# A change to a kernel

A Trainium2 kernel in Tile. Each change is traced through the code before it is run; then its result is given, and at the end why.

## The inputs

From the reference program:

~~~python
D_MODEL = 1024
BATCH = 1
SEQ = 512
DEPTH = 2
A_HEADS = 16
A_KV_HEADS = 4
A_HEAD_DIM = 64
A_REP = A_HEADS // A_KV_HEADS
IDX_HEADS = 8
IDX_DIM = 64
IDX_TOPK_MAX = 256
Q_BLOCK = 128
A_Q = A_HEADS * A_HEAD_DIM
A_KV = A_KV_HEADS * A_HEAD_DIM
A_IN = A_Q + 2 * A_KV + IDX_HEADS * IDX_DIM + IDX_DIM + IDX_HEADS
A_SPLITS = (A_Q, A_Q + A_KV, A_Q + 2 * A_KV, A_Q + 2 * A_KV + IDX_HEADS * IDX_DIM,
            A_Q + 2 * A_KV + IDX_HEADS * IDX_DIM + IDX_DIM)
B_HEADS = 4
B_DK = D_MODEL // 2 // B_HEADS
B_DV = D_MODEL // B_HEADS
B_GATE_RANK = 16
B_GATE_TAU = 16.0
B_CHUNK = 64
B_QK = B_HEADS * B_DK
B_V = B_HEADS * B_DV
B_IN = 2 * B_QK + 2 * B_V + B_GATE_RANK
B_SPLITS = (B_QK, 2 * B_QK, 2 * B_QK + B_V, 2 * B_QK + 2 * B_V)
D_FF = 4 * D_MODEL
ROPE_THETA = 500000.0
ROT_DIM = A_HEAD_DIM // 4
LN_EPS = 1e-5
RMS_EPS = 1e-6
DN_ALPHA = (2 * DEPTH) ** 0.25
DN_BETA = (8 * DEPTH) ** -0.25
N_A_LAYERS = (DEPTH + 1) // 2
N_B_LAYERS = DEPTH // 2
DEPTH_2 = 1
def setup_inputs(seed=0):
    out = dict(first_inputs(seed))
    for name, value in second_inputs(seed + 1).items():
        if name != "x":
            out[name + "_2"] = value
    return out
def setup_inputs(seed=0):
    import zlib
    import numpy as np
    out = dict(_drawn_inputs(seed))
    spreads = {}
    factors = {'b_b_a': 5.668,
     'b_g_norm': 8.0,
     'norm_mix_g_2': 8.0,
     'q_norm_g_2': 8.0,
     'k_norm_g_2': 8.0,
     'conv_b_2': 200.0,
     'mlstm_norm_g_2': 31.79,
     'norm_ffn_g_2': 11.503,
     'final_norm_g_2': 22.954}
    for name, (base, spread) in spreads.items():
        noise = np.random.default_rng([zlib.crc32(name.encode()), seed]).standard_normal(out[name].shape)
        drawn = base * np.exp(spread * noise) if base else spread * noise
        out[name] = jnp.asarray(drawn.astype(out[name].dtype))
    for name, factor in factors.items():
        out[name] = (out[name] * factor).astype(out[name].dtype)
    return out
~~~

## The kernel

This version passes the check below. Parts that the changes do not touch are left out, as marked.

~~~python
from contextlib import ExitStack, contextmanager
import numpy as np
import concourse.bass as bass
import concourse.tile as tile
from concourse import mybir
from concourse.masks import make_identity
from concourse._compat import with_exitstack
F32 = mybir.dt.float32
F32R = mybir.dt.float32r
I32 = mybir.dt.int32
AF = mybir.ActivationFunctionType
ALU = mybir.AluOpType
AX = mybir.AxisListType
PSUM = bass.MemoryType.PSUM
P = 128
S = 512
NT = S // P
D = 1024
KB = D // P
ALPHA = 4.0 ** 0.25
NEG = -1.0e30
TAKEN = -3.0e38
TWO_PI = 2.0 * np.pi
class Net:
    def __init__(self, ctx, tc, ins, out):
        self.tc, self.nc, self.ins, self.out = tc, tc.nc, ins, out
        nc = self.nc
        self.cp = ctx.enter_context(tc.tile_pool(name="cp", bufs=1))
        self.wp = ctx.enter_context(tc.tile_pool(name="wp", bufs=2))
        self.sp = ctx.enter_context(tc.tile_pool(name="sp", bufs=4))
        self.pp = ctx.enter_context(tc.tile_pool(name="pp", bufs=2, space=PSUM))
        self.xt = self.cp.tile([P, NT, D], F32, name="x_tok")
        self.xh = self.cp.tile([P, KB, S], F32R, name="xT_hi")
        self.xl = self.cp.tile([P, KB, S], F32R, name="xT_lo")
        self.ident = self.cp.tile([P, P], F32, name="ident")
# ... lines 36 to 43 left out
        was = self.tc.cur_priority
# ... lines 45 to 54 left out
    def mm(self, ps, lt, rt, first, last):
        self.nc.tensor.matmul(ps, lt, rt, start=first, stop=last)
    def mm3(self, ps, lh, ll, rh, rl, first, last):
        self.mm(ps, lh, rh, first, False)
        self.mm(ps, lh, rl, False, False)
        self.mm(ps, ll, rh, False, last)
    def lo(self, out, x, hi, eng=None):
        (eng or self.nc.vector).tensor_tensor(out, x, hi.bitcast(F32), op=ALU.subtract)
    def hi(self, out, x):
        self.nc.scalar.activation(out, x, AF.Copy)
    def split(self, hi, lo, x):
        self.hi(hi, x)
        self.lo(lo, x, hi)
    def bank(self, tag="t", dt=F32):
        return self.pp.tile([P, 512], dt, tag=tag, bufs={"a": 3, "t": 2, "s": 2, "o": 1}[tag], name="ps_" + tag)
    def wraw(self, srcs, kb, n, name="w"):
        with self.urgent():
            raw = self.wp.tile([P, 2048], F32, tag="raw", name=name + "r")[:, : kb * n]
            rv = raw.rearrange("p (k n) -> p k n", k=kb)
            for psl, ap in srcs:
                self.nc.sync.dma_start(rv[psl], ap)
        return raw, rv
    def wsplit(self, raw, kb, n, name="w", pieces=2):
        with self.urgent():
            wh = self.wp.tile([P, 2048], F32R, tag="wh", name=name + "h")[:, : kb * n]
            wl = self.wp.tile([P, 2048], F32R, tag="wl", name=name + "l")[:, : kb * n]
            step = -(-kb // pieces)
            for i, k0 in enumerate(range(0, kb, step)):
                sl = slice(k0 * n, min(kb, k0 + step) * n)
                self.hi(wh[:, sl], raw[:, sl])
                self.lo(wl[:, sl], raw[:, sl], wh[:, sl], self.nc.gpsimd if (i % 2 == 0) == self.pool_first else self.nc.vector)
        return (wh.rearrange("p (k n) -> p k n", k=kb), wl.rearrange("p (k n) -> p k n", k=kb))
    def wchunk(self, w, r0, kb, c0, n):
# ... lines 88 to 94 stand in the diff
        for t0 in ([tiles] if nck == 1 else [[t] for t in tiles] if serial else [tiles[i : i + 2] for i in range(0, len(tiles), 2)]):
            ps = {}
            for ci in range(nck):
                if ci not in got:
                    got[ci] = chunks[ci]()
                wh, wl, ks = got[ci]
                for t in t0:
                    if ci == 0:
                        ps[t] = self.bank("a")
                    for j, k in enumerate(ks):
                        ts = slice(t * P, (t + 1) * P)
                        self.mm3(ps[t][:, :n], ah(k)[:, ts], al(k)[:, ts], wh[:, j, :], wl[:, j, :],
# ... lines 107 to 112 stand in the diff
        def mk(i):
            return lambda: (*self.wchunk(w, r0 + i * 512, 4, c0, n), list(range(4 * i, 4 * i + 4)))
        return [mk(i) for i in range(kb // 4)]
    def proj_feat(self, w, c0, nblk, evac, late=False):
        xh, xl = self.xh, self.xl
        for b0 in range(0, nblk, 2):
            nb = min(2, nblk - b0)
            wh, wl = self.wchunk(w, 0, KB, c0 + b0 * P, nb * P)
            pss = [self.bank("a") for _ in range(nb)]
            parts = [slice(0, 3 * P), slice(3 * P, S)] if late and b0 == 0 else [slice(0, S)]
            for pi, part in enumerate(parts):
                for b in range(nb):
                    for k in range(KB):
                        sl = slice(b * P, (b + 1) * P)
                        self.mm3(pss[b][:, part], wh[:, k, sl], wl[:, k, sl], xh[:, k, part], xl[:, k, part],
                                 k == 0, k == KB - 1)
                    if pi == len(parts) - 1:
                        evac(b0 + b, pss[b])
    def load_narrow(self, pool, w, c0, n):
        with self.urgent():
            raw = pool.tile([P, KB * n], F32, name="nr", bufs=1)
            self.nc.gpsimd.dma_start(raw.rearrange("p (k n) -> p k n", k=KB), w[:, c0 : c0 + n].rearrange("(k p) n -> p k n", p=P))
            wh = pool.tile([P, KB * n], F32R, name="nh", bufs=1)
            wl = pool.tile([P, KB * n], F32R, name="nl", bufs=1)
            self.hi(wh, raw)
            self.lo(wl, raw, wh, self.nc.gpsimd)
        return wh.rearrange("p (k n) -> p k n", k=KB), wl.rearrange("p (k n) -> p k n", k=KB)
    def proj_narrow(self, wt, n):
        xh, xl = self.xh, self.xl
        wh, wl = wt
        ps = self.bank("a")
        for k in range(KB):
            self.mm3(ps[:n], wh[:, k, :], wl[:, k, :], xh[:, k, :], xl[:, k, :], k == 0, k == KB - 1)
        return ps
    def transpose_half(self, src, oh, ol, t, half, scale=None, shift=None):
        ps = self.bank()
        for j in range(4):
            self.nc.tensor.transpose(ps[:, j * P : (j + 1) * P], src[:, j * P : (j + 1) * P], self.ident)
        pv = ps.rearrange("p (k n) -> p k n", k=4)
        sl = (slice(None), slice(4 * half, 4 * half + 4), slice(t * P, (t + 1) * P))
        self.split(oh[sl], ol[sl], pv)
    def bcast_row(self, dst, row):
        self.nc.sync.dma_start(dst, row.unsqueeze(0).to_broadcast([P, row.shape[0]]))
    def ln_stats(self, src, st, h):
        self.nc.vector.bn_stats(st[:, h, :], src[:, h * 512 : (h + 1) * 512])
    def ln_tile(self, src, st, t, g, b, parts=True):
# ... lines 159 to 162 left out
        nc.scalar.activation(sd, mv[:, 1:2], AF.Sqrt, bias=self.const(1e-5), scale=1.0)
        rs = sp.tile([P, 1], F32, name="rs")
        nc.vector.reciprocal(rs, sd)
        for h in range(2):
            sl = slice(h * 512, (h + 1) * 512)
            x = self.xt[:, t, sl]
# ... lines 169 to 172 left out
def rotary_tables(net, pool, positions, inv):
# ... lines 174 to 176 left out
    pr = pool.tile([NT, P], F32, name="pos_r")
    nc.vector.tensor_copy(pr, pi)
    pt = net.bank("s")
# ... lines 180 to 213 left out
def rotate(net, pool, src, H, t, cc, ss):
# ... lines 215 to 217 left out
    nc.vector.tensor_tensor(a, src[:, :, 0:16], cc[:, t, :].unsqueeze(1).to_broadcast([P, H, 16]), op=ALU.mult)
    nc.vector.tensor_tensor(b[:, :, 0:8], src[:, :, 8:16], ss[:, t, 0:8].unsqueeze(1).to_broadcast([P, H, 8]), op=ALU.mult)
    nc.vector.tensor_tensor(b[:, :, 8:16], src[:, :, 0:8], ss[:, t, 8:16].unsqueeze(1).to_broadcast([P, H, 8]), op=ALU.mult)
    nc.vector.tensor_tensor(a, a, b, op=ALU.add)
    return a
def split_rot(net, pool, src, rot, hi, lo, scale=None):
    nc = net.nc
    for sl, x in ((slice(16, 64), src[:, :, 16:64]), (slice(0, 16), rot)):
        if scale is None:
            net.split(hi[:, :, sl], lo[:, :, sl], x)
        else:
            nc.scalar.activation(hi[:, :, sl], x, AF.Copy, scale=scale)
            nc.vector.scalar_tensor_tensor(lo[:, :, sl], x, scale, hi[:, :, sl].bitcast(F32), op0=ALU.mult, op1=ALU.subtract)
def transpose_stack(net, st, n, dst_of):
    nc = net.nc
    for j0 in range(0, n, 4):
        m = min(4, n - j0)
        ps = net.bank("t", F32R)
        for j in range(m):
# ... lines 237 to 278 stand in the diff
    xk = net.xk()
    with tc.tile_pool(name="da", bufs=1) as da:
        caus = da.tile([P, P], F32, name="caus")
        nc.gpsimd.memset(caus, 0.0)
        nc.gpsimd.affine_select(out=caus, in_=caus, compare_op=ALU.is_ge, fill=-NEG, base=0,
                                pattern=[[-1, P]], channel_multiplier=1)
        bias = [caus] + [da.tile([P, (t + 1) * P], F32, name=f"bias{t}") for t in range(1, NT)]
# ... lines 286 to 295 stand in the diff
            wnar = net.load_narrow(di, w_in, 2048, 72)
            def ev_heads(dst, tofs, h0, scale):
                def f(t, ps):
                    v8 = ps.rearrange("p (h d) -> p h d", h=8)
                    rot = rotate(net, dr, v8, 8, t, cc, ss)
                    st = dr.tile([P, 8, 2, 64], F32R, tag="st", name="hst")
                    split_rot(net, dr, v8, rot, st[:, :, 0, :], st[:, :, 1, :], scale)
                    sv = st.rearrange("p h a d -> p h (a d)")
                    transpose_stack(net, sv, 8, lambda j0, m: dst[:, h0 + j0 : h0 + j0 + m, (t - tofs) * P : (t - tofs + 1) * P])
                return f
            net.proj_tok(*xk, [lambda: (*first, [0, 1, 2, 3]), net.wtok(w_in, 1536, 512)[1]], 512, ev_heads(iqT, 1, 0, None), tiles=range(1, NT))
            ps = net.proj_narrow(wnar, 72)
            nar = dr.tile([P, S], F32, tag="rl", name="nar")[:72]
            nc.vector.tensor_copy(nar, ps[:72])
            for t in range(NT):
                pt = net.bank("t")
                nc.tensor.transpose(pt[:, :72], nar[:, t * P : (t + 1) * P], net.ident[:72, :72])
                nc.vector.tensor_scalar(iws[:, t, :], pt[:, 64:72], float(np.float32(8.0 ** -0.5)), None, op0=ALU.mult)
                kv = pt[:, 0:64].unsqueeze(1)
                rot = rotate(net, dr, kv, 1, t, cc, ss)
                st = dr.tile([P, 4, 64], F32R, name="ikst")
                split_rot(net, dr, kv, rot, st[:, 0:1, :], st[:, 2:3, :])
                nc.gpsimd.tensor_copy(st[:, 1, :], st[:, 0, :])
                nc.gpsimd.tensor_copy(st[:, 3, :], st[:, 2, :])
                pr = net.bank("t", F32R)
                sv = st.rearrange("p (a b) d -> p a (b d)", a=2)
                for a, dst in ((0, ikh), (1, ikl)):
                    nc.tensor.transpose(pr[:, a * P : (a + 1) * P], sv[:, a, :], net.identr)
                    nc.scalar.activation(dst[:, t * P : (t + 1) * P], pr[:, a * P : (a + 1) * P].bitcast(F32), AF.Copy)
            scs = {}
            for t in range(1, NT):
                W = (t + 1) * P
                sc = di.tile([P, S], F32, name=f"sc{t}")[:, :W]
                scs[t] = sc
                for h in range(8):
                    ps = net.bank("s")
                    q = iqT[:, h, (t - 1) * P : t * P]
                    net.mm(ps[:, :W], q, ikh[:, :W], True, False)
                    net.mm(ps[:, :W], q, ikl[:, :W], False, True)
                    rl = dr.tile([P, S], F32, tag="rl", name="rl")[:, :W]
                    nc.scalar.activation(rl, ps[:, :W], AF.Relu, scale=0.125)
                    if h == 0:
                        nc.vector.tensor_scalar(sc, rl, iws[:, t, 0:1], None, op0=ALU.mult)
                    else:
                        nc.vector.scalar_tensor_tensor(sc, rl, iws[:, t, h : h + 1], sc, op0=ALU.mult, op1=ALU.add)
                nc.vector.tensor_tensor(sc[:, W - P : W], sc[:, W - P : W], caus, op=ALU.subtract)
            def ev_kv(t, ps):
                v8 = ps.rearrange("p (h d) -> p h d", h=8)
                kv = v8[:, 0:4, :]
                rot = rotate(net, dr, kv, 4, t, cc, ss)
                st = dr.tile([P, 2, 4, 2, 64], F32R, tag="st", name="kst")
                split_rot(net, dr, kv, rot, st[:, 0, :, 0, :], st[:, 1, :, 0, :])
                nc.gpsimd.tensor_copy(st[:, 0, :, 1, :], st[:, 0, :, 0, :])
                nc.gpsimd.tensor_copy(st[:, 1, :, 1, :], st[:, 1, :, 0, :])
                tsl = slice(t * P, (t + 1) * P)
                for a, dst in ((0, kTh), (1, kTl)):
                    transpose_stack(net, st[:, a].rearrange("p h a d -> p h (a d)"), 4,
# ... lines 353 to 382 stand in the diff
        acc = op.tile([P, NT, D], F32, name="acc")
# ... lines 384 to 400 stand in the diff
    with tc.tile_pool(name="ml", bufs=1) as mp:
        g, b = load_ln(net, mp, I["ln_mlp_g"][i], I["ln_mlp_b"][i])
        acc = mp.tile([P, NT, D], F32, name="acc")
        st = mp.tile([P, NT, 2, 6], F32, name="st")
        hh = mp.tile([P, 8, S], F32R, name="hh")
        hl = mp.tile([P, 8, S], F32R, name="hl")
        NC = 4
        for c in range(NC):
            def ev_up(j, ps):
# ... lines 410 to 412 left out
                net.split(hh[:, j, :], hl[:, j, :], r)
            net.proj_feat(w_up, c * 1024, 8, ev_up, late=c == 0)
            for n in range(2):
                sl = slice(n * 512, (n + 1) * 512)
                def ev(t, ps):
                    if c == 0:
                        nc.vector.scalar_tensor_tensor(acc[:, t, sl], net.xt[:, t, sl], ALPHA, ps, op0=ALU.mult, op1=ALU.add)
                    else:
                        nc.vector.tensor_tensor(acc[:, t, sl], acc[:, t, sl], ps, op=ALU.add)
                    if c == NC - 1:
                        net.ln_stats(acc[:, t, :], st[:, t], n)
                        if n == 1:
                            net.ln_tile(acc[:, t, :], st[:, t], t, g, b, parts)
                            if after is not None:
                                after(t)
                net.proj_tok(lambda k: hh[:, k, :], lambda k: hl[:, k, :], net.wtok(w_dn, n * 512, 512, r0=c * 1024), 512, ev,
                             serial=c == NC - 1 and n == 1)
# ... lines 430 to 432 left out
def layer_b(net):
    nc, tc, I = net.nc, net.tc, net.ins
    w_in, w_o = I["b_w_in"][0], I["b_w_o"][0]
    xh, xl = net.xh, net.xl
    H, DV, C = 4, 256, P
    NCH = S // C
    with tc.tile_pool(name="gb", bufs=1) as gb, tc.tile_pool(name="gt", bufs=2) as gt:
# ... lines 440 to 446 left out
        qT = gb.tile([P, H, S], F32, name="gqT")
# ... lines 448 to 452 left out
        wnar = net.load_narrow(gb, w_in, 3072, 16)
        net.proj_feat(w_in, 0, 4, ev_q, late=True)
# ... lines 455 to 457 left out
        al = gt.tile([32, S], F32, tag="x", name="al")
        nc.gpsimd.memset(al, 1.0)
        ps = net.proj_narrow(wnar, 16)
# ... lines 461 to 505 left out
        for dst, c0 in ((r, 2048), (v, 1024)):
# ... lines 507 to 516 left out
        for c in range(NCH):
# ... lines 518 to 524 left out
            if c < NCH - 1:
# ... lines 526 to 530 left out
                pt = net.bank("t")
# ... lines 532 to 538 left out
            for hp in range(2):
                ps = net.bank("s")
                po.append(ps)
                for hh in range(2):
# ... lines 543 to 548 left out
                    nc.scalar.activation(y[:, h * DV : (h + 1) * DV], o, AF.Square, accum_out=ssq[:, h : h + 1])
            if c < NCH - 1:
                for hp in range(2):
                    ps = net.bank("a")
                    for hh in range(2):
# ... lines 554 to 557 left out
                            nc.vector.tensor_copy(st[h], o)
                        else:
                            nc.vector.scalar_tensor_tensor(st[h], st[h], el[:, h : h + 1], o, op0=ALU.mult, op1=ALU.add)
            sd = gt.tile([P, H], F32, name="sdv")
            nc.scalar.activation(sd, ssq, AF.Sqrt, scale=1.0 / DV, bias=net.const(1e-6))
            nc.vector.reciprocal(sd, sd)
            for h in range(H):
                es = slice(h * DV, (h + 1) * DV)
                nc.vector.scalar_tensor_tensor(y[:, es], po[h // 2][:, (h % 2) * DV : (h % 2 + 1) * DV], sd[:, h : h + 1],
# ... lines 567 to 574 stand in the diff
    have = {}
    def piece(cg, pool):
        if not have:
            cd = have["cd"] = pool.tile([P, KB], F32, name="cond")
            nc.sync.dma_start(cd, I["c_2"][0].rearrange("(k p) -> p k", p=P))
            nc.scalar.activation(cd, cd, AF.Silu)
            ones = have["ones"] = pool.tile([P, 1], F32R, name="ones1")
            nc.vector.tensor_copy(ones, net.const(1.0))
        cd, ones = have["cd"], have["ones"]
        acc = pool.tile([P, D], F32, name="mod_acc")
        for k in range(KB):
            raw = pool.tile([P, D], F32, name="mod_raw", bufs=3)
            nc.sync.dma_start(raw, w[k * P : (k + 1) * P, cg * D : (cg + 1) * D])
            if k == 0:
                nc.vector.tensor_scalar(acc, raw, cd[:, 0:1], None, op0=ALU.mult)
            else:
                nc.vector.scalar_tensor_tensor(acc, raw, cd[:, k : k + 1], acc, op0=ALU.mult, op1=ALU.add)
        ah = pool.tile([P, D], F32R, name="mod_h")
        al = pool.tile([P, D], F32R, name="mod_l")
        net.hi(ah, acc)
        net.lo(al, acc, ah)
# ... lines 596 to 598 left out
        for n in range(2):
            sl = slice(n * 512, (n + 1) * 512)
            ps = net.bank("s")
            net.mm(ps[0:1, :], ones, ah[:, sl], True, False)
            net.mm(ps[0:1, :], ones, al[:, sl], False, True)
# ... lines 604 to 623 left out
    nc.scalar.activation(sd, sd, AF.Sqrt, bias=net.const(1e-6), scale=1.0 / D)
# ... lines 625 to 627 left out
def rms_mod(net, pool, t, a, b, sq=None):
# ... lines 629 to 636 left out
        sl = slice(h * 512, (h + 1) * 512)
# ... lines 638 to 640 left out
def head_rms(net, pool, x, H, d, name, tag="hsq", bufs=2):
# ... lines 642 to 646 left out
    nc.scalar.activation(ss, ss, AF.Sqrt, bias=net.const(1e-6), scale=1.0 / d)
    nc.vector.reciprocal(ss, ss)
    return ss
def second(net):
    nc, tc, I = net.nc, net.tc, net.ins
    xh, xl = net.xh, net.xl
    w_in, w_out = I["w_in_2"][0], I["w_out_2"][0]
    H = 4
    xk = net.xk()
    with tc.tile_pool(name="sm", bufs=1) as sm:
# ... lines 657 to 661 left out
        oah = sm.tile([P, 4, S], F32R, name="oah")
        oal = sm.tile([P, 4, S], F32R, name="oal")
        cw = sm.tile([P, 48], F32, name="cw")
        with tc.tile_pool(name="sa", bufs=1) as sa:
            qT = sa.tile([P, 8, S], F32R, name="aqT")
            kTh = sa.tile([P, 2, S], F32R, name="akTh")
            kTl = sa.tile([P, 2, S], F32R, name="akTl")
            v = sa.tile([P, NT, 2, 64], F32, name="av")
            with tc.tile_pool(name="sr", bufs=2) as sr:
# ... lines 671 to 673 left out
                wnar = net.load_narrow(sr, w_in, 2816, 16)
                def rope(x, Hn, t, cg, sg):
                    rs = head_rms(net, sr, x, Hn, 64, f"a{Hn}", tag="xr", bufs=3)
                    v3 = lambda tl: tl[:, : Hn * 64].rearrange("p (h d) -> p h d", h=Hn)
                    raw = v3(sr.tile([P, 512], F32, tag="xr", name="xr", bufs=3))
# ... lines 679 to 692 left out
                def ev_q(t, ps):
# ... lines 694 to 697 left out
                    transpose_stack(net, st.rearrange("p h a d -> p h (a d)"), 8,
                                    lambda j0, m: qT[:, j0 : j0 + m, t * P : (t + 1) * P])
                net.proj_tok(*xk, net.wtok(w_in, 0, 512), 512, ev_q)
                def ev_kv(t, ps):
                    xn = rope(ps[:, 0:128], 2, t, tabs["ck"], tabs["sk"])
                    st = sr.tile([P, 2, 2, 2, 64], F32R, tag="st", name="kst", bufs=1)
                    net.split(st[:, 0, :, 0, :], st[:, 1, :, 0, :], xn)
                    nc.gpsimd.tensor_copy(st[:, 0, :, 1, :], st[:, 0, :, 0, :])
                    nc.gpsimd.tensor_copy(st[:, 1, :, 1, :], st[:, 1, :, 0, :])
                    tsl = slice(t * P, (t + 1) * P)
                    for i, dst in ((0, kTh), (1, kTl)):
                        transpose_stack(net, st[:, i].rearrange("p h a d -> p h (a d)"), 2,
                                        lambda j0, m: dst[:, j0 : j0 + m, tsl])
                    nc.scalar.activation(v[:, t].rearrange("p g d -> p (g d)"), ps[:, 128:256], AF.Copy)
                net.proj_tok(*xk, net.wtok(w_in, 512, 256), 256, ev_kv)
                ps = net.proj_narrow(wnar, 16)
# ... lines 714 to 716 left out
                nc.scalar.activation(gr, ps[:16], AF.Identity, bias=gb, scale=1.0)
                pt = net.bank("t")
                for t in range(NT):
                    nc.tensor.transpose(pt[:, t * 16 : (t + 1) * 16], gr[:, t * P : (t + 1) * P], net.ident[:16, :16])
                nc.vector.tensor_copy(gates, pt[:, :64].rearrange("p (t g) -> p t g", t=NT))
                cw48 = sr.tile([48, P], F32, name="cw48", bufs=1)
                nc.sync.dma_start(cw48[0:40, :], I["conv_w_2"][0].rearrange("k (b p) -> (k b) p", p=P))
                nc.sync.dma_start(cw48[40:48, :], I["conv_b_2"][0].rearrange("(b p) -> b p", p=P))
                pc = net.bank("t")
                nc.tensor.transpose(pc[:, :48], cw48, net.ident[:48, :48])
                nc.vector.tensor_copy(cw, pc[:, :48])
# ... lines 728 to 734 stand in the diff
                for k in (0, 1, 3, 4):
                    sh = k - 2
                    o = slice(max(0, -sh), S - max(0, sh))
                    i = slice(max(0, sh), S - max(0, -sh))
                    nc.vector.scalar_tensor_tensor(y[:, o], ps[:, i], cw[:, k * 8 + j : k * 8 + j + 1], y[:, o],
                                                   op0=ALU.mult, op1=ALU.add)
            for j in (0, 4, 2, 6):
                net.proj_feat(w_in, 768 + j * P, 2, lambda b, ps: ev_conv(j + b, ps))
            net.proj_tok(*xk, net.wtok(w_in, 2304, 512), 512,
                         lambda t, ps: nc.scalar.activation(og[:, t, :], ps, AF.Copy))
        mlstm(net, qk, v1, og, prep)
        mix_out(net, w_out, oah, oal)
    ffn(net)
def axial_tables(net, pool):
# ... lines 749 to 754 left out
    for n, g in (("q", I["q_norm_g_2"]), ("k", I["k_norm_g_2"])):
# ... lines 756 to 761 left out
        for nm, tab, gg in (("c", c, gt), ("s", s, gs.rearrange("p a b d -> p (a b d)"))):
            o = pool.tile([P, NT, 64], F32, name="tab" + nm + n, bufs=1)
# ... lines 764 to 766 left out
def mlstm_prep(net, mb, gates):
    nc, tc, I = net.nc, net.tc, net.ins
    H = 4
# ... lines 770 to 776 left out
    rl = mb.tile([36, S], F32R, name="rowl")
    with tc.tile_pool(name="mp", bufs=1) as mp:
# ... lines 779 to 790 left out
        nc.scalar.activation(ab, ab, AF.Exp, scale=-1.0)
        nc.scalar.activation(ab, ab, AF.Ln, bias=net.const(1.0))
# ... lines 793 to 799 left out
        for d in range(2):
            rows = []
            for nm, src in (("f", lf), ("i", li)):
                pr = net.bank("s")
# ... lines 804 to 817 left out
            pt = net.bank("t")
# ... lines 819 to 844 left out
def mlstm(net, qk, v1, og, prep):
    nc, tc, I = net.nc, net.tc, net.ins
    H = 4
    cm, sel, em, bd, bo, rh, rl = prep
    with tc.tile_pool(name="mb", bufs=1) as mb, tc.tile_pool(name="mt", bufs=2) as mt:
# ... lines 850 to 858 left out
        for h in range(H):
# ... lines 860 to 866 left out
            for d in range(2):
                pr = net.bank("t")
# ... lines 869 to 873 left out
                acc = [net.bank("a") for _ in range(2)]
                den = mt.tile([P, NT], F32, name="den")
                ws = []
                for a in range(NT):
# ... lines 878 to 885 left out
                    al = slice(bs[0] * P, (bs[-1] + 1) * P)
                    nc.vector.tensor_tensor(w[:, al], w[:, al], ss[a][:, al], op=ALU.mult)
                    ws.append(w)
                for b in range(NT):
                    as_ = list(range(0, b + 1)) if d == 0 else list(range(b, NT))
                    o = acc[b // 2][:, (b % 2) * 256 : (b % 2) * 256 + 129]
                    for n, a in enumerate(as_):
                        nc.tensor.matmul(o, ws[a][:, b * P : (b + 1) * P], v1[:, a, h, 0:129], start=n == 0, stop=n == len(as_) - 1)
                for q in range(2):
                    nc.scalar.activation(den[:, 2 * q : 2 * q + 2], acc[q].rearrange("p (a b) -> p a b", a=2)[:, :, 128], AF.Abs)
                nc.vector.tensor_tensor(den, den, em[:, d, :, h], op=ALU.max)
                nc.vector.reciprocal(den, den)
                for b in range(NT):
                    o = acc[b // 2][:, (b % 2) * 256 : (b % 2) * 256 + 128]
                    if d == 0:
                        nc.scalar.activation(hacc[:, b, h, :], o, AF.Identity, scale=den[:, b : b + 1])
                    else:
                        nc.vector.scalar_tensor_tensor(hacc[:, b, h, :], o, den[:, b : b + 1], hacc[:, b, h, :], op0=ALU.mult, op1=ALU.add)
        for t in range(NT):
            hv = hacc[:, t].rearrange("p h d -> p (h d)")
            rs = head_rms(net, mt, hv, H, P, "m")
            nc.vector.tensor_tensor(hacc[:, t], hacc[:, t], rs.unsqueeze(2).to_broadcast([P, H, P]), op=ALU.mult)
            nc.vector.tensor_tensor(hv, hv, og[:, t, :], op=ALU.mult)
            net.transpose_half(hv, net.xh, net.xl, t, 1)
def mix_out(net, w_out, oah, oal):
    nc, tc, I = net.nc, net.tc, net.ins
    with tc.tile_pool(name="mo", bufs=1) as mo:
        g1 = mo.tile([P, D], F32, name="g1")
        net.bcast_row(g1, net.mod[2])
        a, b = load_mod(net, mo, 4, 3)
# ... lines 916 to 927 stand in the diff
                nc.vector.tensor_tensor(net.xt[:, t, sl], net.xt[:, t, sl], tmp, op=ALU.add)
                rms_half(net, mo, sq[:, t, :], net.xt[:, t, :], c)
# ... lines 930 to 936 stand in the diff
    with tc.tile_pool(name="ff", bufs=1) as fp:
        g2 = fp.tile([P, D], F32, name="g2")
        gf = fp.tile([P, D], F32, name="gf")
        net.bcast_row(g2, net.mod[5])
        net.bcast_row(gf, I["final_norm_g_2"])
        acc = fp.tile([P, NT, D], F32, name="acc")
        hh = fp.tile([P, 8, S], F32R, name="hh")
        hl = fp.tile([P, 8, S], F32R, name="hl")
        sq = fp.tile([P, NT, 2], F32, name="fsq")
        groups = [(0, 8), (8, 8), (16, 6)]
        for gi, (b0, nb) in enumerate(groups):
            for j0 in range(0, nb, 2):
# ... lines 949 to 953 left out
                def ev_u(j, ps):
                    s = sg[j]
                    nc.vector.tensor_tensor(s, s, ps, op=ALU.mult)
                    net.split(hh[:, j0 + j, :], hl[:, j0 + j, :], s)
                net.proj_feat(wg, (b0 + j0) * P, 2, ev_g, late=gi == 0 and j0 == 0)
                net.proj_feat(wu, (b0 + j0) * P, 2, ev_u)
            last = gi == len(groups) - 1
            for n in range(2):
                sl = slice(n * 512, (n + 1) * 512)
                def chunk(k0, kb):
                    return lambda: (*net.wchunk(wd, (b0 + k0) * P, kb, n * 512, 512), list(range(k0, k0 + kb)))
                chunks = [chunk(k0, min(4, nb - k0)) for k0 in range(0, nb, 4)]
                def ev(t, ps):
                    o, x = acc[:, t, sl], net.xt[:, t, sl]
                    if gi == 0:
                        nc.scalar.activation(o, ps, AF.Copy)
                    elif not last:
                        nc.vector.tensor_tensor(o, o, ps, op=ALU.add)
                        nc.gpsimd.tensor_tensor(o, o, g2[:, sl], op=ALU.mult)
                        nc.gpsimd.tensor_tensor(x, x, o, op=ALU.add)
                    else:
                        nc.vector.tensor_tensor(o, ps, g2[:, sl], op=ALU.mult)
                        nc.vector.tensor_tensor(x, x, o, op=ALU.add)
                        nc.scalar.activation(o, x, AF.Square, accum_out=sq[:, t, n : n + 1])
                        if n == 1:
                            rs = rms_rstd(net, sq[:, t, :])
                            for q in range(2):
                                qs = slice(q * 512, (q + 1) * 512)
                                nc.vector.scalar_tensor_tensor(net.xt[:, t, qs], net.xt[:, t, qs], rs, gf[:, qs], op0=ALU.mult, op1=ALU.mult)
                                nc.sync.dma_start(net.out[0, t * P : (t + 1) * P, qs], net.xt[:, t, qs])
                net.proj_tok(lambda k: hh[:, k, :], lambda k: hl[:, k, :], chunks, 512, ev, serial=last and n == 1)
def load_x(net, src, w=None):
# ... lines 986 to 988 left out
    with net.urgent():
        if w is not None:
            raw = net.wp.tile([P, 2048], F32, tag="raw", name="wr")
# ... lines 992 to 1040 left out
def tile_net(ctx: ExitStack, tc: tile.TileContext, ins, out, first=0, last=4):
    net = Net(ctx, tc, ins, out)
    dp = ctx.enter_context(tc.tile_pool(name="dr_mod", bufs=1, space=bass.MemoryType.DRAM))
    net.mod = dp.tile([6, D], F32, name="mod")
    fw = load_x(net, ins["x"][0], ins["a_w_in"][0][0:512, 1536:2048] if first == 0 else None)
    if first == 4:
        with tc.tile_pool(name="ada", bufs=1) as ap:
# ... lines 1048 to 1052 left out
    for s in range(first, last + 1):
# ... lines 1054 to 1061 left out
        elif s == 3:
            with tc.tile_pool(name="s0", bufs=1) as s0:
# ... lines 1064 to 1073 left out
def kernel(**inputs):
# ... lines 1075 to 1077 left out
    arrays, args = {}, {}
    data = {n: np.ascontiguousarray(inputs[n]) for n in _INS}
    data.update(shape_constants())
    for name, a in data.items():
        arrays[f"in_{name}_dram"] = a
        args[name] = nc.dram_tensor(f"in_{name}_dram", a.shape, mybir.dt.from_np(a.dtype), kind="ExternalInput").ap()
# ... lines 1084 to 1088 left out
~~~

## The check

Each version is built for the chip and then run in the instruction-level simulator with its race detector on. The run must end, and the outputs must be finite and agree with the reference within bounds. A version can fail by a data race, a semaphore race, a deadlock, NaN or inf, wrong values, a read of memory that it has not written, or a refusal by the build. The simulator fills memory that was never written with NaN and refuses most reads of bytes that still belong to an earlier tile. Tile gives a tile its slot at its first write; tiles of one tag take their slots in the order in which the code first writes them, while other ready work may be reordered; a deadlock over slots is found when the kernel is built.

## Change 1, to the kernel above

~~~diff
--- before.py
+++ after.py
@@ -88,7 +88,10 @@
         src = w[r0 : r0 + kb * P, c0 : c0 + n].rearrange("(k p) n -> p k n", p=P)
         raw, _ = self.wraw([(slice(0, P), src)], kb, n)
         return self.wsplit(raw, kb, n)
-    def proj_tok(self, ah, al, chunks, n, evac, tiles=range(NT), serial=False):
+    def proj_tok(self, *args, **kw):
+        for _ in self.proj_steps(*args, **kw):
+            pass
+    def proj_steps(self, ah, al, chunks, n, evac, tiles=range(NT), serial=False):
         tiles = list(tiles)
         nck = len(chunks)
         got = {}
@@ -107,6 +110,7 @@
                                  ci == 0 and j == 0, ci == nck - 1 and j == len(ks) - 1)
                     if ci == nck - 1:
                         evac(t, ps[t][:, :n])
+            yield
     def xk(self):
         return lambda k: self.xh[:, k, :], lambda k: self.xl[:, k, :]
     def wtok(self, w, c0, n, r0=0, kb=KB):
@@ -237,42 +241,39 @@
             nc.tensor.transpose(ps[:, j * P : (j + 1) * P], st[:, j0 + j, :], net.identr)
         v = ps[:, : m * P].bitcast(F32).rearrange("p (j n) -> p j n", j=m)
         nc.scalar.activation(dst_of(j0, m), v, AF.Copy)
-def softmax_pv(net, pool, t, W, nkb, qT, kTh, kTl, v, groups, rep, bias, oh, ol, kofs, otag, stags, ptb):
+def softmax_pv(net, pool, t, W, nkb, qT, kTh, kTl, v, heads, bias, oh, ol, half):
     nc = net.nc
     tsl = slice(t * P, (t + 1) * P)
-    pso = net.bank(otag)
-    for gi, g in enumerate(groups):
-        pt = pool.tile([P, NT, rep, P], F32, name="pt", bufs=ptb)
-        for r in range(rep):
-            h = g * rep + r
-            ps = net.bank(stags[h % len(stags)])
-            net.mm(ps[:, :W], qT[:, h, tsl], kTh[:, g, :W], True, False)
-            net.mm(ps[:, :W], qT[:, h, tsl], kTl[:, g, :W], False, True)
-            mn = pool.tile([P, 1], F32, name="mn", bufs=4)
-            pr = pool.tile([P, 512], F32, name="prob", bufs=4)
-            if bias is not None:
-                nc.vector.tensor_tensor_reduce(pr[:, :W], ps[:, :W], bias, 1.0, 3.0e38, ALU.add, ALU.min, mn)
-                src = pr[:, :W]
-            else:
-                nc.vector.tensor_reduce(mn, ps[:, :W], axis=AX.X, op=ALU.min)
-                src = ps[:, :W]
-            sm = pool.tile([P, 1], F32, name="sum", bufs=4)
-            nc.scalar.activation(pr[:, :W], src, AF.Exp, bias=mn, scale=-1.0, accum_out=sm)
-            rc = pool.tile([P, 1], F32, name="rcp", bufs=4)
-            nc.vector.reciprocal(rc, sm)
-            nc.gpsimd.tensor_tensor(pr[:, :W], pr[:, :W], rc.to_broadcast([P, W]), op=ALU.mult)
-            pst = net.bank("t")
-            for kb in range(nkb):
-                nc.tensor.transpose(pst[:, kb * P : (kb + 1) * P], pr[:, kb * P : (kb + 1) * P], net.ident)
-            ptv = pst[:, : nkb * P].rearrange("p (k n) -> p k n", k=nkb)
-            if r % 2 == 0:
-                nc.vector.tensor_copy(pt[:, :nkb, r, :], ptv)
-            else:
-                nc.scalar.activation(pt[:, :nkb, r, :], ptv, AF.Copy)
+    pso = net.bank("o")
+    sm = pool.tile([P, 8], F32, name="sum", bufs=2)
+    for r, (h, g) in enumerate(heads):
+        ps = net.bank("s")
+        net.mm(ps[:, :W], qT[:, h, tsl], kTh[:, g, :W], True, False)
+        net.mm(ps[:, :W], qT[:, h, tsl], kTl[:, g, :W], False, True)
+        mn = pool.tile([P, 1], F32, name="mn", bufs=4)
+        pr = pool.tile([P, 512], F32, name="prob", bufs=4)
+        if bias is not None:
+            nc.vector.tensor_tensor_reduce(pr[:, :W], ps[:, :W], bias, 1.0, 3.0e38, ALU.add, ALU.min, mn)
+            src = pr[:, :W]
+        else:
+            nc.vector.tensor_reduce(mn, ps[:, :W], axis=AX.X, op=ALU.min)
+            src = ps[:, :W]
+        nc.scalar.activation(pr[:, :W], src, AF.Exp, bias=mn, scale=-1.0, accum_out=sm[:, r : r + 1])
+        pst = net.bank("t")
         for kb in range(nkb):
-            net.mm(pso[gi * 64 : gi * 64 + 64, :], v[:, kb, g, :], pt[:, kb].rearrange("p r n -> p (r n)"), kb == 0, kb == nkb - 1)
-    pv = pso.rearrange("p (r n) -> p r n", r=rep)
-    net.split(oh[:, kofs : kofs + rep, tsl], ol[:, kofs : kofs + rep, tsl], pv)
+            nc.tensor.transpose(pst[:, kb * P : (kb + 1) * P], pr[:, kb * P : (kb + 1) * P], net.ident)
+        pt = pool.tile([P, 512], F32, name="pt", bufs=4)
+        if r % 2 == 0:
+            nc.vector.tensor_copy(pt[:, :W], pst[:, :W])
+        else:
+            nc.scalar.activation(pt[:, :W], pst[:, :W], AF.Copy)
+        for kb in range(nkb):
+            net.mm(pso[:, r * 64 : r * 64 + 64], pt[:, kb * P : (kb + 1) * P], v[:, kb, g, :], kb == 0, kb == nkb - 1)
+    rc = pool.tile([P, 8], F32, name="rcp", bufs=2)
+    nc.vector.reciprocal(rc, sm)
+    y = pool.tile([P, 8, 64], F32, name="yat", bufs=2)
+    nc.vector.tensor_tensor(y, pso.rearrange("p (h d) -> p h d", h=8), rc.unsqueeze(2).to_broadcast([P, 8, 64]), op=ALU.mult)
+    net.transpose_half(y.rearrange("p h d -> p (h d)"), oh, ol, t, half)
 def layer_a(net, first):
     nc, tc, I = net.nc, net.tc, net.ins
     w_in, w_o = I["a_w_in"][0], I["a_w_o"][0]
@@ -286,10 +287,10 @@
         kTh = da.tile([P, 4, S], F32R, name="kTh")
         kTl = da.tile([P, 4, S], F32R, name="kTl")
         v = da.tile([P, NT, 4, 64], F32, name="v")
-        qT = da.tile([P, 16, S], F32R, name="qT")
+        qT = [da.tile([P, 8, S], F32R, name=f"qT{c}") for c in range(2)]
         with tc.tile_pool(name="di", bufs=1) as di, tc.tile_pool(name="dr", bufs=2) as dr:
             cc, ss = rotary_tables(net, di, I["positions"], I["inv_a"])
-            iqT = di.tile([P, 8, 3 * P], F32R, name="iqT")
+            iqT = da.tile([P, 8 * S], F32R, tag="iq", name="iqT")[:, : 24 * P].rearrange("p (h n) -> p h n", h=8)
             ikh = di.tile([P, S], F32R, name="ikh")
             ikl = di.tile([P, S], F32R, name="ikl")
             iws = di.tile([P, NT, 8], F32, name="iws")
@@ -353,30 +354,50 @@
                                     lambda j0, m: dst[:, j0 : j0 + m, tsl])
                 nc.scalar.activation(v[:, t], v8[:, 4:8, :], AF.Copy)
             net.proj_tok(*xk, net.wtok(w_in, 1024, 512), 512, ev_kv)
-            for c in range(2):
-                net.proj_tok(*xk, net.wtok(w_in, c * 512, 512), 512, ev_heads(qT, 0, c * 8, -0.125))
-            for t in range(1, NT):
+            def attend(t, gp, oh, ol, half):
+                softmax_pv(net, di, t, (t + 1) * P, t + 1, qT[gp], kTh, kTl, v, [(r, 2 * gp + r // 4) for r in range(8)],
+                           bias[t], oh, ol, half)
+            def best(t):
                 sc = scs[t]
                 for rnd in range(16):
                     m8 = dr.tile([P, 8], F32, name=f"m8_{t}")
                     nc.vector.max(m8, sc)
                     nc.vector.match_replace(sc, m8, sc, TAKEN)
                 nc.vector.tensor_scalar(bias[t], sc, TAKEN, -NEG, op0=ALU.not_equal, op1=ALU.mult)
-        with tc.tile_pool(name="dp", bufs=1) as dp:
-            for t in range(NT):
-                for gp in range(2):
-                    softmax_pv(net, dp, t, (t + 1) * P, t + 1, qT, kTh, kTl, v, (2 * gp, 2 * gp + 1), 4,
-                               bias[t], net.xh, net.xl, 4 * gp, "a", "sos", 3)
-    out_ln(net, 0, lambda gp: [
-        (slice(64 * b, 64 * b + 64), lambda c0, n, b=b, gp=gp: w_o[gp * 512 + b * 256 : gp * 512 + b * 256 + 256, c0 : c0 + n]
-         .rearrange("(r d) n -> d r n", d=64)) for b in range(2)])
+            oa = da.tile([P, 2, 4, S], F32R, tag="iq", name="oa")
+            net.proj_tok(*xk, net.wtok(w_in, 0, 512), 512, ev_heads(qT[0], 0, 0, -0.125))
+            attend(0, 0, oa[:, 0], oa[:, 1], 0)
+            for t in range(1, NT):
+                best(t)
+            step = net.proj_steps(*xk, net.wtok(w_in, 512, 512), 512, ev_heads(qT[1], 0, 0, -0.125))
+            attend(1, 0, oa[:, 0], oa[:, 1], 0)
+            next(step)
+            attend(2, 0, oa[:, 0], oa[:, 1], 0)
+            for _ in step:
+                pass
+            attend(3, 0, oa[:, 0], oa[:, 1], 0)
+            part = out_part(net, w_o, lambda k: oa[:, 0, k, :], lambda k: oa[:, 1, k, :])
+            attend(0, 1, net.xh, net.xl, 1)
+            attend(1, 1, net.xh, net.xl, 1)
+            next(part)
+            attend(2, 1, net.xh, net.xl, 1)
+            for _ in part:
+                pass
+            attend(3, 1, net.xh, net.xl, 1)
+    out_ln(net, 0, w_o, True)
 def load_ln(net, pool, g, b):
     gt = pool.tile([P, D], F32, name="ln_g")
     bt = pool.tile([P, D], F32, name="ln_b")
     net.bcast_row(gt, g)
     net.bcast_row(bt, b)
     return gt, bt
-def out_ln(net, i, rows):
+def out_part(net, w_o, ah, al):
+    for c in range(2):
+        sl = slice(c * 512, (c + 1) * 512)
+        def ev(t, ps):
+            net.nc.vector.scalar_tensor_tensor(net.xt[:, t, sl], net.xt[:, t, sl], ALPHA, ps, op0=ALU.mult, op1=ALU.add)
+        yield from net.proj_steps(ah, al, [lambda: (*net.wchunk(w_o, 0, 4, c * 512, 512), list(range(4)))], 512, ev)
+def out_ln(net, i, w_o, half=False):
     nc, tc, I = net.nc, net.tc, net.ins
     with tc.tile_pool(name="ol", bufs=1) as op:
         g, b = load_ln(net, op, I["ln_mix_g"][i], I["ln_mix_b"][i])
@@ -384,17 +405,14 @@
         st = op.tile([P, NT, 2, 6], F32, name="st")
         for c in range(2):
             def mk(gp):
-                def f():
-                    raw, _ = net.wraw([(psl, fn(c * 512, 512)) for psl, fn in rows(gp)], 4, 512)
-                    return (*net.wsplit(raw, 4, 512), list(range(4 * gp, 4 * gp + 4)))
-                return f
+                return lambda: (*net.wchunk(w_o, gp * 512, 4, c * 512, 512), list(range(4 * gp, 4 * gp + 4)))
             def ev(t, ps):
                 sl = slice(c * 512, (c + 1) * 512)
-                nc.vector.scalar_tensor_tensor(acc[:, t, sl], net.xt[:, t, sl], ALPHA, ps, op0=ALU.mult, op1=ALU.add)
+                nc.vector.scalar_tensor_tensor(acc[:, t, sl], net.xt[:, t, sl], 1.0 if half else ALPHA, ps, op0=ALU.mult, op1=ALU.add)
                 net.ln_stats(acc[:, t, :], st[:, t], c)
                 if c == 1:
                     net.ln_tile(acc[:, t, :], st[:, t], t, g, b)
-            net.proj_tok(*net.xk(), [mk(0), mk(1)], 512, ev, serial=True)
+            net.proj_tok(*net.xk(), [mk(1)] if half else [mk(0), mk(1)], 512, ev, serial=True)
 def mlp(net, i, extra=None, parts=True, after=None):
     nc, tc, I = net.nc, net.tc, net.ins
     w_up, w_dn = I["mlp_w_up"][i], I["mlp_w_down"][i]
@@ -567,8 +585,7 @@
                                                r[:, c, es], op0=ALU.mult, op1=ALU.mult)
             for hf in range(2):
                 net.transpose_half(y[:, hf * 512 : (hf + 1) * 512], xh, xl, c, hf)
-    out_ln(net, 1, lambda gp: [
-        (slice(0, P), lambda c0, n, gp=gp: w_o[gp * 512 : gp * 512 + 512, c0 : c0 + n].rearrange("(k p) n -> p k n", p=P))])
+    out_ln(net, 1, w_o)
 def ada(net):
     nc, I = net.nc, net.ins
     w = I["w_ada_2"][0]
@@ -728,7 +745,7 @@
             prep = mlstm_prep(net, sm, gates)
             with tc.tile_pool(name="sp2", bufs=1) as sp2:
                 for t in range(NT):
-                    softmax_pv(net, sp2, t, S, NT, qT, kTh, kTl, v, (0, 1), 4, None, oah, oal, 0, "o", "s", 2)
+                    softmax_pv(net, sp2, t, S, NT, qT, kTh, kTl, v, [(r, r // 4) for r in range(8)], None, oah, oal, 0)
             def ev_conv(j, ps):
                 y = qk[:, j, :]
                 nc.scalar.activation(y, ps, AF.Identity, bias=cw[:, 40 + j : 41 + j], scale=cw[:, 16 + j : 17 + j])
@@ -916,12 +933,8 @@
         sq = mo.tile([P, NT, 2], F32, name="msq")
         for c in range(2):
             sl = slice(c * 512, (c + 1) * 512)
-            def ch0():
-                raw, _ = net.wraw([(slice(64 * g, 64 * g + 64), w_out[g * 256 : g * 256 + 256, sl].rearrange("(r d) n -> d r n", d=64))
-                                   for g in range(2)], 4, 512)
-                return (*net.wsplit(raw, 4, 512), list(range(4)))
-            def ch1():
-                return (*net.wchunk(w_out, 512, 4, c * 512, 512), list(range(4, 8)))
+            def mk(i):
+                return lambda: (*net.wchunk(w_out, i * 512, 4, c * 512, 512), list(range(4 * i, 4 * i + 4)))
             def ev(t, ps):
                 tmp = mo.tile([P, 512], F32, name="mtmp", bufs=2)
                 nc.vector.tensor_tensor(tmp, ps, g1[:, sl], op=ALU.mult)
@@ -930,7 +943,7 @@
                 if c == 1:
                     rms_mod(net, mo, t, a, b, sq[:, t, :])
             net.proj_tok(lambda k: oah[:, k, :] if k < 4 else net.xh[:, k, :], lambda k: oal[:, k, :] if k < 4 else net.xl[:, k, :],
-                         [ch0, ch1], 512, ev, serial=True)
+                         [mk(0), mk(1)], 512, ev, serial=True)
 def ffn(net):
     nc, tc, I = net.nc, net.tc, net.ins
     wg, wu, wd = I["w_gate_2"][0], I["w_up_2"][0], I["w_down_2"][0]
~~~

### Trace

1. Hunks in order.
- `proj_tok` becomes a drain over the generator `proj_steps`, which yields after each tile group.
- `softmax_pv`: PV output becomes token-major in one "o" bank, with tiles `sum`, `rcp`, `yat`, `pt`, `prob`, `mn`, then `transpose_half`.
- `layer_a`: `qT` splits in two; `iqT` moves to pool `da`, tag "iq"; `oa` takes the same tag; attention now runs while `di` and `dr` are open; `out_part` updates `net.xt` early.
- `out_ln`: takes `w_o` and `half`. `layer_b` passes `w_o`.
- `second` and `mix_out`: head list and plain row order of `w_out`.

2. Generator. Does interleaving change any group? With two chunks and tiles 0..3, groups are [0,1] and [2,3]. The first `next(step)` fetches both chunks (both `wh`/`wl` slots), emits tiles 0 and 1, and yields. `attend(2, 0, ...)` takes nothing from `wp`, so `got` still holds both chunks for tiles 2 and 3. With one chunk, all four tiles form one group, each evacuated right after its matmuls, so three "a" banks rotate. `proj_tok` exhausts the generator. The final `yield` stands inside the tile-group loop, after the chunk loop. Good.

3. PSUM in `softmax_pv`. Head r writes `pso[:, r*64 : r*64+64]` for kb = 0..nkb-1, start at kb 0. The Trainium skill's PSUM page says `first_mm` clears the bits of the whole bank over the written quadrants, not the data. Head 1's start comes after head 0's last matmul, so no group is open. At r=7 columns 448..511 end the bank. All eight 64-column groups keep their data. Bank counts are 3+2+2+1 = 8.

4. Operands of PV. Stationary is `pt[:, kb*P:(kb+1)*P]`, keys on partitions and 128 tokens in columns; moving is `v[:, kb, g, :]`, keys by 64. Output is tokens by 64. Both are F32 in SBUF. `pt` is written over `:W`; W = (t+1)*128 = nkb*128, so every read column was written. For t=0 it is 128, for t=3 it is 512. `sm` receives columns 0..7, one per head, before `reciprocal`. The vector multiply has one PSUM tensor, `pso`, and one SBUF operand. Legal.

5. Layout against weights. `y` is head-major, 512 columns; `transpose_half` puts columns k*128..k*128+127 into block k. `wchunk` takes row (k p), so feature h*64+d meets the same weight row. For gp=1, half=1 gives blocks 4..7 and `mk(1)` reads rows 512..1023. For `second`, half 0 fills `oah[:, 0:4]`, and `mk(0)` reads rows 0..511. These agree. Heads use g = 2*gp + r//4: gp 0 gives 0,1 and gp 1 gives 2,3.

6. Does `attend(0, 1, net.xh, ...)` overwrite projection input? `for _ in step` precedes it, so all q projections are already traced and the write is a tracked write-after-read. `out_part` reads `oa`, not `xh`. The residual is `ALPHA * xt + part` for both column halves, then `1.0 * xt + rest`; the sum matches the old one. The closures over `c` and `sl` are called while their own c is current, and the generator does not move to c=1 before c=0 is done.

7. Bias. `attend(0,0)` uses `caus`; every `best(t)` for t = 1..3 is written before `attend(1,0)`. The last `iqT` read is in the score loop, before `oa`'s first write in `attend(0,0)`, so the tag "iq" slot can be released. iqT takes 3072 of 4096 elements. No cycle.

8. Space, since about 20 KiB of softmax tiles moved into `di` while `dr` is still open. Bytes per partition:
- `cp`: `xt`, `xh`, `xl` 3 × 16384 = 49152, `ident` 512: 49664.
- `wp`: three tags × 2 × 8192 = 49152. Sum 98816.
- `da`: `caus` 512; biases 1024+1536+2048 = 4608; `kTh`, `kTl` 16384; `v` 4096; `qT0`, `qT1` 32768; "iq" 16384: 74752. Sum 173568.
- `di`: `ikh`, `ikl` 4096; `iws` 128; narrow weights 3 × 2304 = 6912; `sc1..3` 6144. That is 17280. Sum 190848.
- `di`, new: `prob` 4 × 2048 = 8192; `pt` 8192; `yat` 2 × 2048 = 4096: 20480. Sum 211328.
- `dr`, bufs 2: `st` 2 × 4096 = 8192; `rl` 4096; `ikst` 2048: 14336. Sum 225664.

The rotary temporaries, `identr`, `cc`, `ss` and the `sp` statistics come on top. The Trainium skill's SBUF page gives 224 KiB active and about 208 KiB usable after the descriptor scratch, which is 212992. The total is already 12672 over without the small tiles.

9. Is that count consistent with the passing version? There `da` was 58368, `di` held 17280 plus an `iqT` of 8*384*4 = 12288, and `dr` 14336: 98816+58368+29568+14336 = 201088, under 212992. The `dp` pool (`pt` 3 × 8192, `prob` 8192 = 32768) opened only after `di` and `dr` closed: 98816+58368+32768 = 189952. The change adds 4096 for "iq" net of the old `iqT`, and 20480 of softmax tiles: 225664. The counts reconcile.

10. Could slots overlap? Here only a shared tag shares slots; `sc`, `ikh`, narrow weights and `st` have other tags than `prob`, `pt`, `yat`. All three pools (`da`, `di`, `dr`) are open together, and `dr` must stay open for `ev_heads`. Dead tiles such as `nr` keep their reservation. No printed line closes this.

11. The `second` use: `sp2` held 2 × 8192 + 8192 = 24576 before and about 20.5 KiB now. Smaller, so closed there.

12. Weighing: ordering, banks, layout and arithmetic hold. The SBUF total in `layer_a` exceeds the usable partition on every schedule and is met at allocation, before any simulation. The left-out lines can only add tiles. The forecast is a refusal by the build for lack of space; the remaining doubt is how much the builder really reserves.

Verdict before the run: the build refuses it (chance of passing: 21 in 100).

### Result

The version was refused by the build.

~~~text
ValueError: Not enough space for pool "di" with 39.3125 kb per partition, max_allocated=0 in MemoryType.SB. There was 37.25 kb per partition left
  Pool allocated at kernel.py:291
  line 1099, in kernel: tile_net(tc, args, out)
~~~

## Trying a fix

Step 8 found this. The message's 39.3125 kb is `di` alone, which the softmax tiles swelled; 37.25 kb is what must hold `di` and then `dr`. `sc` beside `bias`, and `prob` beside the finished `rl`, are duplicates, so sharing supplies the space.

~~~diff
--- before.py
+++ after.py
@@ -252,5 +252,5 @@
         net.mm(ps[:, :W], qT[:, h, tsl], kTl[:, g, :W], False, True)
         mn = pool.tile([P, 1], F32, name="mn", bufs=4)
-        pr = pool.tile([P, 512], F32, name="prob", bufs=4)
+        pr = pool.tile([P, 512], F32, tag="rl", name="prob", bufs=2)
         if bias is not None:
             nc.vector.tensor_tensor_reduce(pr[:, :W], ps[:, :W], bias, 1.0, 3.0e38, ALU.add, ALU.min, mn)
@@ -263,5 +263,5 @@
         for kb in range(nkb):
             nc.tensor.transpose(pst[:, kb * P : (kb + 1) * P], pr[:, kb * P : (kb + 1) * P], net.ident)
-        pt = pool.tile([P, 512], F32, name="pt", bufs=4)
+        pt = pool.tile([P, 512], F32, name="pt", bufs=2)
         if r % 2 == 0:
             nc.vector.tensor_copy(pt[:, :W], pst[:, :W])
@@ -272,5 +272,5 @@
     rc = pool.tile([P, 8], F32, name="rcp", bufs=2)
     nc.vector.reciprocal(rc, sm)
-    y = pool.tile([P, 8, 64], F32, name="yat", bufs=2)
+    y = pool.tile([P, 8, 64], F32, tag="rl", name="yat", bufs=2)
     nc.vector.tensor_tensor(y, pso.rearrange("p (h d) -> p h d", h=8), rc.unsqueeze(2).to_broadcast([P, 8, 64]), op=ALU.mult)
     net.transpose_half(y.rearrange("p h d -> p (h d)"), oh, ol, t, half)
@@ -327,5 +327,5 @@
             for t in range(1, NT):
                 W = (t + 1) * P
-                sc = di.tile([P, S], F32, name=f"sc{t}")[:, :W]
+                sc = bias[t]
                 scs[t] = sc
                 for h in range(8):
@@ -356,5 +356,5 @@
             net.proj_tok(*xk, net.wtok(w_in, 1024, 512), 512, ev_kv)
             def attend(t, gp, oh, ol, half):
-                softmax_pv(net, di, t, (t + 1) * P, t + 1, qT[gp], kTh, kTl, v, [(r, 2 * gp + r // 4) for r in range(8)],
+                softmax_pv(net, dr, t, (t + 1) * P, t + 1, qT[gp], kTh, kTl, v, [(r, 2 * gp + r // 4) for r in range(8)],
                            bias[t], oh, ol, half)
             def best(t):
~~~

Without softmax tiles and `sc`, `di` falls to about 13.1 kb. `dr` holds `st` 8, `rl` 4, `ikst` 2, `pt` 4 and small tiles, about 18.4 kb, leaving some 5.75 kb for the unprinted rotary temporaries, likely 2 kb. Each shared slot is released by code that stands before its next claimant, so no slot cycle appears. The final `tensor_scalar` works in place on identical addresses. The unprinted sizes and faults hidden behind the refusal remain the risk. Chance of passing: 83 in 100.

The patched version passed the check.

The run confirms space and the shared slots for the check; no chip ran the patched version. It cures the fault and keeps change 1's interleaving. It gives up possible overlap: `pt` has two slots instead of four, `prob` and `yat` share two, also in `second`. Sharing is not the only saving: it frees 18432 bytes, and cutting `pt` to two slots frees 4096 more. No hunk was tested alone. The rotary size was a guess at left-out lines. The dead `nr`, `nh` and `nl`, 6912 bytes, are another place to save.

## Why change 1 failed

Pools open together reserve every tag times its `bufs`, dead tiles included; this comes from the message and the code. The figure of 208 KiB usable is from the Trainium skill's SBUF page. Before change 1 the lines were protected because `dp` opened only after `di` and `dr` had closed.

On a chip. The build refuses this version, so no program exists and nothing reaches a chip.

The trace in hindsight. Steps 8 and 10 decided it: the sums 173568, 190848, 211328 and 225664 hold, and the softmax tiles shared no tag with the dead ones. Step 9's 201088 and 189952 hold too. The trace did not name the failing pool. Its printed tiles pass the limit only once `dr` is added, while the build stops at `di`, because small and left-out tiles count too. Step 8 set those aside openly. Step 12's doubt about the real reservation is settled: the space left agrees with the 208 KiB figure to within about 1,300 bytes, mostly tiles not summed. The patched version keeps the interleaving and PV layout of steps 2 to 6, and its pass agrees with them.

To carry over. When a change adds or enlarges tiles, or holds pools open together that were not before, add up the largest tile of every tag times its `bufs` across all pools open together, dead tiles included, and compare the sum with about 208 KiB per partition.
